# A change to a kernel

A Trainium2 kernel in raw Bass. Each change is traced through the code before it is run; then its result is given, and at the end why.

## The inputs

From the reference program:

~~~python
D_MODEL = 1024
BATCH = 1
SEQ = 256
DEPTH = 2
DEC_BATCH = 8
DEC_SEQ = 4
PAST_LEN = 1024
PAGE_SIZE = 128
N_HEADS = 16
HEAD_DIM = D_MODEL // N_HEADS
KV_HEADS = 4
HEADS_PER_KV = N_HEADS // KV_HEADS
KV_WIDTH = KV_HEADS * HEAD_DIM
ROT_DIM = HEAD_DIM // 4
ROPE_THETA = 500000.0
CMP_BLOCK = 32
SEL_BLOCK = 64
CMP_PER_SEL = SEL_BLOCK // CMP_BLOCK
TOP_N = 8
WINDOW = 512
Q_BLOCK = 64
N_BRANCH = 3
FORCE_BONUS = float(HEADS_PER_KV + 1)
NSA_IN_WIDTH = N_HEADS * HEAD_DIM + 6 * KV_WIDTH + N_BRANCH * N_HEADS
CONV_WIDTH = 3
CONV_DIM = D_MODEL
D_FF = (7 * D_MODEL) // 2
N_EXPERTS = 8
TOP_K = 2
N_ATTN_LAYERS = (DEPTH + 1) // 2
N_CONV_LAYERS = DEPTH // 2
N_DENSE_FFN = (DEPTH + 1) // 2
N_MOE_FFN = DEPTH // 2
EPS = 1e-6
kernel_name = 'nsa_shortconv_moe_hybrid_step'
~~~

The reference program's inputs, by name, type and shape:

~~~text
x_prompt: float32 [1, 256, 1024]
x_sample: float32 [8, 4, 1024]
cache_cmp_kv: float32 [1, 80, 128, 2, 4, 64]
cache_sel_kv: float32 [1, 80, 128, 2, 4, 64]
cache_win_kv: float32 [1, 8, 512, 2, 4, 64]
state_conv: float32 [1, 8, 2, 1024]
page_table: int32 [8, 8]
c_prompt: float32 [1, 1024]
c_sample: float32 [8, 1024]
w_ada: float32 [2, 1024, 6144]
b_ada: float32 [2, 6144]
g_norm_mix: float32 [2, 1024]
g_norm_ffn: float32 [2, 1024]
g_norm_final: float32 [1024]
w_nsa_in: float32 [1, 1024, 2608]
w_nsa_out: float32 [1, 1024, 1024]
w_cmp_k: float32 [1, 32, 64, 64]
pe_cmp_k: float32 [1, 32, 64]
w_cmp_v: float32 [1, 32, 64, 64]
pe_cmp_v: float32 [1, 32, 64]
w_conv_in: float32 [1, 1024, 3072]
w_conv: float32 [1, 3, 1024]
w_conv_out: float32 [1, 1024, 1024]
w_ff_gu: float32 [1, 1024, 7168]
w_ff_down: float32 [1, 3584, 1024]
w_router: float32 [1, 1024, 8]
b_router: float32 [1, 8]
w_moe_gu: float32 [1, 8, 1024, 7168]
w_moe_down: float32 [1, 8, 3584, 1024]
~~~

## The kernel

This version passes the check below. Parts that the changes do not touch are left out, as marked.

~~~python
from contextlib import ExitStack
import concourse.bass as bass
from concourse import mybir
F32 = mybir.dt.float32
F32R = mybir.dt.float32r
I32 = mybir.dt.int32
ALU = mybir.AluOpType
ACT = mybir.ActivationFunctionType
AX = mybir.AxisListType.X
D = 1024
DC = D // 128
SEQ = 256
NB, NT = 8, 4
NTOK = SEQ + NB * NT
HD = 64
FF = 3584
NE = 8
KVW = 256
PROJ = 2560
TAIL = 544
SCALE = HD ** -0.5
BIG = 1.0e30
EPS = 1e-6
RING = 6
SLOT = 2048
SLOTS_E = 128
TILES_E = 42
SPLIT = 3
HALF = SLOT // 2
SPLIT_F = 2
SPLIT_A = 2
TURN_BANK = [3, 4, 5, 7]
TILES_A = 48
TILES_F = 42
SPLIT_AT_F = TILES_A
SPLIT_AT_C = TILES_A + TILES_F
TILES_C = 16
SPLIT_AT_M = SPLIT_AT_C + TILES_C
TOK = [(0, 128), (128, 128), (256, 32)]
CONSTS = [("ident", 128), ("causal", 256), ("rot", 128), ("ckcos", 32), ("cksin", 32), ("tcos", 24), ("tsin", 24),
# ... lines 41 to 43 left out
AT = {}
# ... lines 45 to 48 left out
NCONST = _o
class Count:
    def __init__(self, sem):
        self.sem, self.n = sem, 0
    def inc(self, ins):
        ins.then_inc(self.sem, 1)
        self.n += 1
    def wait(self, eng):
        eng.wait_ge(self.sem, self.n)
def trunk(nc, A, O):
    with ExitStack() as ctx:
        def sb(name, shape, dt=F32):
            return ctx.enter_context(nc.sbuf_tensor(name, shape, dt))
        def sem(name):
            return ctx.enter_context(nc.semaphore(name))
        ps = ctx.enter_context(nc.psum_tensor("ps", [128, 8, 512], F32))
        ring = sb("ring", [128, RING, SLOT])
        con = sb("con", [128, NCONST])
        xT = sb("xT", [128, DC, NTOK])
# ... lines 68 to 70 left out
        def moe_sb(name, shape, dt=F32R):
            return moe_ctx.enter_context(nc.sbuf_tensor(name, shape, dt))
# ... lines 73 to 75 left out
        DT = moe_sb("DT", [128, NTOK])
# ... lines 77 to 83 left out
        small = sb("small", [128, 128])
        pgt = sb("pgt", [1, 64], I32)
        cnti = sb("cnti", [1, 1], I32)
        wr = sb("wr", [128, DC, 8])
        br = sb("br", [128, 8])
        ada_ctx = ExitStack()
        def ada_sb(name, shape, dt=F32R):
            return ada_ctx.enter_context(nc.sbuf_tensor(name, shape, dt))
# ... lines 92 to 101 left out
        def early_sb(name, shape):
            return early.enter_context(nc.sbuf_tensor(name, shape, F32))
        work = early_sb("work", [128, 17472])
        qT = early_sb("qT", [128, 8, SEQ])
        kTp = early_sb("kTp", [128, 2, 2, SEQ])
        qbd = early_sb("qbd", [128, NB, 64])
        kTn = early_sb("kTn", [128, 2, 2, 32])
        vP = early_sb("vP", [128, 3, 560])
# ... lines 110 to 115 left out
        def dense_sb(name, shape, dt=F32R):
            return dense_ctx.enter_context(nc.sbuf_tensor(name, shape, dt))
# ... lines 118 to 125 left out
        def conv_sb(name, shape, dt=F32R):
            return conv_ctx.enter_context(nc.sbuf_tensor(name, shape, dt))
# ... lines 128 to 137 left out
        outN = out_ctx.enter_context(nc.sbuf_tensor("outN", [128, 3, D], F32))
# ... lines 139 to 150 left out
        def C(name, p=128):
            o, w = AT[name]
            return con[0:p, o:o + w]
# ... lines 154 to 172 left out
        TS = work[:, 0:8192].rearrange("p (i b g n) -> p i b g n", i=2, b=2, g=2)
        TW = work[:, 8192:12288].rearrange("p (i b g n) -> p i b g n", i=2, b=2, g=2)
# ... lines 175 to 185 left out
        SSBANK = [2, 6, 0, 0, 6]
        CSBANK = [3, 7]
# ... lines 188 to 190 left out
        selE, cw, pos = [x[:, :, 0:8] for x in (selP, cwP, posP)]
        lg = route[:, 84:108].rearrange("p (t e) -> p t e", t=3)
        mE = route[:, 108:124]
        slotw = route[:, 524:525]
        cur = route[:, 124:140].rearrange("p (a t) -> p a t", a=4)
        rkA = route[:, 140:332].rearrange("p (t j i) -> p t j i", t=3, j=8)
        rkB = route[:, 332:524].rearrange("p (t j i) -> p t j i", t=3, j=8)
        Ssb = attn[:, 0:1536].rearrange("p (i n) -> p i n", i=3)
        PTs = attn[:, 1536:2560].rearrange("p (i n) -> p i n", i=2)
        ScP = attn[:, 2560:2816].rearrange("p (t n) -> p t n", t=2)
        PTc = attn[:, 2816:3072].rearrange("p (t n) -> p t n", t=2)
        SS = attn[:, 0:1632]
        PT = attn[:, 1632:1632 + 1920].rearrange("p (k n) -> p k n", k=15)
        ropet = attn[:, 0:512].rearrange("p (k n) -> p k n", k=4)
        praw = attn[:, 1024:1056].rearrange("p (k n) -> p k n", k=2)
        ckt = attn[:, 1056:1584]
        rank = work[:, 13312:15624].rearrange("p (k t j i) -> p k t j i", k=2, t=4, j=17)
        gtmp = work[:, 15624:15816].rearrange("p (t h b) -> p t h b", t=4, b=3)
        osb = qT[:, 0, 0:128]
        selneg = smp[:, 0:68].rearrange("p (t j) -> p t j", t=4)
        score = smp[:, 68:136].rearrange("p (t j) -> p t j", t=4)
        PcG = smp[:, 136:264].rearrange("p (t n) -> p t n", t=4)
        grow = smp[:, 264:276].rearrange("p (t b) -> p t b", t=4)
        ckP = smp[:, 276:292]
        peb = small[:, 44:46]
        mx4, sm4 = smp[:, 296:300], smp[:, 300:304]
        s_slot = [sem(f"s_slot{i}") for i in range(RING)]
        s_lo_ready = sem("s_lo_ready")
        s_pe_read = sem("s_pe_read")
        s_consts_in = sem("s_consts_in")
        s_rows_in = sem("s_rows_in")
        s_c_in = sem("s_c_in")
        s_x_in = sem("s_x_in")
        s_router_in = sem("s_router_in")
        s_pages_in = sem("s_pages_in")
        s_wbd_clear = sem("s_wbd_clear")
        s_wbd_in = sem("s_wbd_in")
        s_cexp = sem("s_cexp")
        s_cs_split = sem("s_cs_split")
        s_csilu = sem("s_csilu")
        s_rows_turned = sem("s_rows_turned")
        s_rowsT_ready = sem("s_rowsT_ready")
        s_x_turned = sem("s_x_turned")
        s_x_ready = sem("s_x_ready")
        s_mod_ready = sem("s_mod_ready")
        s_sq_ready = sem("s_sq_ready")
        s_ss_done = sem("s_ss_done")
        s_std_ready = sem("s_std_ready")
        s_rstd_ready = sem("s_rstd_ready")
        s_xhat_ready = sem("s_xhat_ready")
        s_h_prompt = sem("s_h_prompt")
        s_h_sample = sem("s_h_sample")
        s_proj_done = sem("s_proj_done")
        s_proj_dve = sem("s_proj_dve")
        s_proj_act = sem("s_proj_act")
# ... lines 246 to 348 left out
        def quarter(w, r0, c0, kcs, width):
            return w[r0:r0 + 128 * kcs, c0:c0 + width].rearrange("(k p) n -> p k n", p=128)
        stream = []
        def pair(w, c0, width=512):
            for h in range(2):
                stream.append([(0, 128, quarter(w, 512 * h, c0, 4, width), 4)])
        ada_at, cmp_at = [], []
        for hh in range(4):
            for q in range(6):
                k = 6 * hh + q
                ada_at += [len(stream), len(stream) + 1]
                pair(A["w_ada"][k // 12], (k % 12) * 512)
                if q < 4:
                    cmp_at.append(len(stream))
                    stream.append(("page", "cmp", 4 * (hh % 2) + q, hh // 2))
        T_NSA = len(stream)
        for ct in range(4):
            pair(A["w_nsa_in"][0], ct * 512)
        stream.append([(0, 128, quarter(A["w_nsa_in"][0], 0, 2560, 8, 48), 8)])
        pair(A["w_nsa_in"][0], 4 * 512)
        T_SEL = len(stream)
        tile_k, tile_v = {}, {}
        for kv, tau in ((0, 0), (0, 1), (1, 0), (0, 2), (1, 1), (0, 3), (1, 2), (1, 3)):
            (tile_k, tile_v)[kv][tau] = len(stream)
            for b in (2 * tau, 2 * tau + 1):
                stream.append(("page", "sel", b, kv))
            stream.append(("win", tau, kv))
        T_WO = len(stream)
        for ch in range(2):
            for gp in range(2):
                w = A["w_nsa_out"][0].rearrange("(g r d) n -> g d r n", g=4, r=4)
                stream.append([(64 * g2, 64, w[2 * gp + g2][:, :, ch * 512:ch * 512 + 512], 4) for g2 in range(2)])
        T_FU = len(stream)
        for j in range(7):
            pair(A["w_ff_gu"][0], j * 512)
            pair(A["w_ff_gu"][0], FF + j * 512)
        T_FD = len(stream)
        for ch in range(2):
            for i in range(7):
                stream.append([(0, 128, quarter(A["w_ff_down"][0], 512 * i, ch * 512, 4, 512), 4)])
        T_CI = len(stream)
        for jt in range(2):
            for wh in range(3):
                pair(A["w_conv_in"][0], wh * 1024 + jt * 512)
        T_CO = len(stream)
        for ch in range(2):
            pair(A["w_conv_out"][0], ch * 512)
        T_MOE = len(stream)
        total = [0] * RING
        need = []
        for n, ent in enumerate(stream):
            q = n % RING
            total[q] += 16 * ({"page": 8, "win": 2}[ent[0]] if isinstance(ent, tuple) else len(ent))
            need.append(total[q])
        freed = []
        n_split = n_read = 0
        for n in range(T_MOE):
            if n in ada_at or n >= T_FU:
                n_split += 1
                freed.append((s_lo_ready, 2 * n_split))
            else:
                n_read += 1
                freed.append((s_pe_read, n_read))
        def wait_tile(pe, n):
            pe.wait_ge(s_slot[n % RING], need[n])
        def wait_expert_tile(eng, e, i):
            q = (T_MOE + i) % RING
            eng.wait_ge(s_slot[q], e * (16 * TILES_E // RING) + (total[q] + 16 * (i // RING + 1)))
        def slot(n, kc=4):
            w = {4: 512, 8: 48}[kc]
            return ring[:, n % RING, 0:kc * w].rearrange("p (k n) -> p k n", k=kc)
        def dst_n(ap):
            n = 1
            for d_ in ap.shape[1:]:
                n *= d_
            return n
        def turned(j, dst):
            np_, n = dst.shape[0], dst_n(dst)
            src = ps[0:np_, TURN_BANK[j % 4] if j < 64 else 4 + (j - 64) % 3, 0:n]
            return src if len(dst.shape) == 2 else src.rearrange("p (k n) -> p k n", n=dst.shape[2])
        J_SEL = 64
        def j_keys(tau):
            return J_SEL + 12 * tau + 4 * max(tau - 1, 0)
        def j_probs(tau):
            return J_SEL + 12 * min(tau + 2, 4) + 4 * tau
        def pages(n):
            return ring[:, n % RING, :].rearrange("p (k n) -> p k n", k=8)
        block = ctx.enter_context(nc.Block())
        @block.sync
        def _(sp):
            sp.dma_start(pgt[:], A["page_table"].rearrange("(o b) p -> o (b p)", o=1)).then_inc(s_pages_in, 16)
            page = {}
            for n, ent in enumerate(stream):
                if n == cmp_at[0]:
                    sp.wait_ge(s_pages_in, 16)
                if isinstance(ent, tuple) and ent[0] == "page":
                    _, kind, b, kv = ent
                    src = A["cache_cmp_kv"] if kind == "cmp" else A["cache_sel_kv"]
                    if kind == "cmp" or kv == 0:
                        page[b] = [sp.value_load(pgt[0:1, b * 8 + j:b * 8 + j + 1], min_val=0, max_val=src.shape[1] - 1)
                                   for j in range(8)]
                if n >= RING:
                    sp.wait_ge(*freed[n - RING])
                if isinstance(ent, tuple) and ent[0] == "page":
                    for j in range(8):
                        sp.dma_start(pages(n)[:, j, :], src[0, bass.ds(page[b][j], 1), :, kv].rearrange("o r g d -> (o r) (g d)")
                                     ).then_inc(s_slot[n % RING], 16)
                    continue
                if isinstance(ent, tuple):
                    _, tau, kv = ent
                    for b2 in range(2):
                        sp.dma_start(pages(n)[:, 4 * b2:4 * b2 + 4, :],
                                     A["cache_win_kv"][0, 2 * tau + b2, :, kv].rearrange("(j p) g d -> p j (g d)", p=128)
                                     ).then_inc(s_slot[n % RING], 16)
                    continue
                for p0, pn, src, kc in ent:
                    sp.dma_start(slot(n, kc)[p0:p0 + pn], src).then_inc(s_slot[n % RING], 16)
            def experts(rnd):
                with sp.Fori(0, NE) as e:
                    for i in range(TILES_E):
                        sp.wait_ge(s_lo_ready, (e + NE * rnd) * (2 * TILES_E) + 2 * (SPLIT_AT_M + i - RING + 1))
                        if i < 28:
                            j, u, h = i // 4, (i // 2) % 2, i % 2
                            src = A["w_moe_gu"][0, bass.ds(e, 1), 512 * h:512 * h + 512,
                                                u * FF + j * 512:u * FF + j * 512 + 512
                                                ].rearrange("o (k p) n -> p (o k) n", p=128)
                            dst = slot(T_MOE + i)
                        else:
                            src = A["w_moe_down"][0, bass.ds(e, 1), 256 * (i - 28):256 * (i - 27), :
                                                  ].rearrange("o (k p) n -> p (o k) n", p=128)
                            dst = ring[:, (T_MOE + i) % RING, :].rearrange("p (k n) -> p k n", k=2)
                        sp.dma_start(dst, src).then_inc(s_slot[(T_MOE + i) % RING], 16)
            experts(0)
            sp.wait_ge(s_count_ready, 1)
            c = sp.value_load(cnti[0:1, 0:1], min_val=0, max_val=NTOK)
            for rnd in (1, 2):
                with sp.If(c > SLOTS_E * rnd):
                    experts(rnd)
        @block.gpsimd
        def _(g):
            g.wait_ge(s_wbd_clear, 1)
            for kv, nm_ in enumerate(("w_cmp_k", "w_cmp_v")):
                for g2 in range(2):
                    g.dma_start(wbd[64 * g2:64 * g2 + 64, kv, :, 64 * g2:64 * g2 + 64],
                                A[nm_][0].rearrange("l d e -> d l e")).then_inc(s_wbd_in, 16)
            n = 0
            g.wait_ge(s_rope_done, 6)
            for o_p, o_s, c0 in ((2, 3, 1024), (4, 5, 1536), (6, None, 2048)):
                g.dma_start(O[o_p][0, 0].rearrange("(t p) k g d -> p t (k g d)", p=128),
                            proj[:, 0:2, c0:c0 + 512]).then_inc(s_stored, 16)
                n += 1
                if o_s is not None:
                    g.dma_start(O[o_s][0].rearrange("b t k g d -> (b t) (k g d)"),
                                proj[0:32, 2, c0:c0 + 512]).then_inc(s_stored, 16)
                    n += 1
                else:
                    for b in range(NB):
                        g.dma_start(O[7][0, b, 508:512].rearrange("t k g d -> t (k g d)"),
                                    proj[4 * b:4 * b + 4, 2, c0:c0 + 512]).then_inc(s_stored, 16)
                        n += 1
            g.wait_ge(s_stored, 16 * n)
            g.sem_inc(s_kv_stored, 1)
            g.wait_ge(s_x_ready, 16)
            g.dma_start(O[7][0, :, 0:508].rearrange("b r k g d -> b (r k g d)"),
                        A["cache_win_kv"][0, :, 4:512].rearrange("b r k g d -> b (r k g d)")).then_inc(s_stored, 16)
            n += 1
            g.wait_ge(s_tail_rows, 2)
            g.dma_start(O[8][0, 0], tailrow[0:2, :]).then_inc(s_stored, 16)
            g.dma_start(O[9][0].rearrange("b j d -> (b j) d"), tailrow[2:18, :]).then_inc(s_stored, 16)
            n += 2
            g.wait_ge(s_stored, 16 * n)
            g.sem_inc(s_tail_stored, 1)
            g.wait_ge(s_final_rows, 6)
            g.dma_start(O[0][0].rearrange("(t p) d -> p t d", p=128), outN[:, 0:2, :]).then_inc(s_stored, 16)
            g.dma_start(O[1].rearrange("b t d -> (b t) d"), outN[0:32, 2, :]).then_inc(s_stored, 16)
            n += 2
            g.wait_ge(s_stored, 16 * n)
        @block.scalar
        def _(a):
            a.dma_start(rowsC[0:8, :], A["c_prompt"].rearrange("s (c p) -> (s c) p", p=128)).then_inc(s_c_in, 16)
            a.dma_start(rowsC[8:72, :], A["c_sample"].rearrange("s (c p) -> (s c) p", p=128)).then_inc(s_c_in, 16)
            a.dma_start(con[:], A["consts"]).then_inc(s_consts_in, 16)
            a.dma_start(rowsA, A["b_ada"].rearrange("l (c p) -> (l c) p", p=128)).then_inc(s_rows_in, 16)
            a.dma_start(rowsB[0:16, :], A["g_norm_mix"].rearrange("l (c p) -> (l c) p", p=128)).then_inc(s_rows_in, 16)
            a.dma_start(rowsB[16:32, :], A["g_norm_ffn"].rearrange("l (c p) -> (l c) p", p=128)).then_inc(s_rows_in, 16)
            a.dma_start(rowsB[32:40, :], A["g_norm_final"].rearrange("(c p) -> c p", p=128)).then_inc(s_rows_in, 16)
            a.dma_start(rowsB[40:64, :], A["w_conv"][0].rearrange("j (c p) -> (j c) p", p=128)).then_inc(s_rows_in, 16)
            for kv, nm_ in enumerate(("pe_cmp_k", "pe_cmp_v")):
                for g2 in range(2):
                    a.dma_start(rowsP[:, kv * 128 + g2 * 64:kv * 128 + g2 * 64 + 64], A[nm_][0]).then_inc(s_rows_in, 16)
            a.dma_start(xrow[:, 0:2, :], A["x_prompt"][0].rearrange("(t p) d -> p t d", p=128)).then_inc(s_x_in, 16)
            a.dma_start(xrow[0:32, 2, :], A["x_sample"].rearrange("b t d -> (b t) d")).then_inc(s_x_in, 16)
# ... lines 541 to 544 left out
            def ada_hi(i):
                n = ada_at[i]
                wait_tile(a, n)
                if i >= SPLIT_A:
                    a.wait_ge(s_tile_done, 2 * (i - SPLIT_A + 1))
                a.activation(ahi[:, i % SPLIT_A, :], ring[:, n % RING, :], ACT.Copy).then_inc(s_split_hi, 2)
            def ffn_hi(i):
                wait_tile(a, T_FU + i)
                if i >= SPLIT_F:
                    a.wait_ge(s_tile_done, 2 * (SPLIT_AT_F + i - SPLIT_F + 1))
                a.activation(fhi[:, i % SPLIT_F, :], ring[:, (T_FU + i) % RING, :], ACT.Copy).then_inc(s_split_hi, 2)
            def conv_hi(i):
                wait_tile(a, T_CI + i)
                if i >= SPLIT_F:
                    a.wait_ge(s_tile_done, 2 * (SPLIT_AT_C + i - SPLIT_F + 1))
                a.activation(chi[:, i % SPLIT_F, :], ring[:, (T_CI + i) % RING, :], ACT.Copy).then_inc(s_split_hi, 2)
            def take(j, dst):
                a.wait_ge(s_bank_turned, j + 1)
                a.activation(dst, turned(j, dst), ACT.Copy).then_inc(s_bank_act, 1)
            def squares(n):
                for c in range(DC):
                    a.wait_ge(s_x_ready, 8 * n + c + 1)
                    if n and c == 0:
                        a.wait_ge(s_h_sample, n)
                    a.activation(nT[:, c, :], xT[:, c, :], ACT.Square).then_inc(s_sq_ready, 1)
            def deviation(n):
                a.wait_ge(s_ss_done, n + 1)
                a.activation(std[:], ps[:, SSBANK[n], 0:NTOK], ACT.Sqrt, bias=C("eps"), scale=1.0 / D).then_inc(s_std_ready, 1)
            def scale_shift(n):
                lay, v = n // 2, 3 * (n % 2)
                a.wait_ge(s_mod_ready, lay + 1)
                for c in range(DC):
                    a.wait_ge(s_xhat_ready, 8 * n + c + 1)
                    a.activation(hT[:, c, 0:SEQ], nT[:, c, 0:SEQ], ACT.Identity, bias=modT[:, lay, v, c, 0:1],
                                 scale=modT[:, lay, v + 1, c, 0:1]).then_inc(s_h_prompt, 1)
            def norm(n):
                squares(n)
                a.wait_ge(s_xhat_ready, 8 * n)
                if n == 1:
                    ffn_hi(0)
                if n == 2:
                    conv_hi(0)
                deviation(n)
                if n < 4:
                    scale_shift(n)
# ... lines 590 to 593 left out
            for hh in range(4):
                for q in range(6):
# ... lines 596 to 599 left out
                    if q < 4:
                        if q == 0 and hh:
                            a.wait_ge(s_cmp_done, hh)
                        for h in range(2):
# ... lines 604 to 607 left out
            def project(ct):
                a.wait_ge(s_proj_done, ct + 1)
                src, dst = ps[:, 3 * (ct % 2) + 1, :], proj[:, 1, ct * 512:ct * 512 + 512]
                for g2 in range(2 if ct < 2 else 1):
                    if ct < 2:
                        ins = a.activation(dst.rearrange("p (r g d) -> p g r d", r=4, g=2)[:, g2],
                                           src.rearrange("p (g r d) -> p g r d", g=2, r=4)[:, g2], ACT.Copy)
                    else:
                        ins = a.activation(dst, src, ACT.Copy)
                ins.then_inc(s_proj_act, 1)
            for ct in range(4):
# ... lines 619 to 623 left out
            a.wait_ge(s_gates_done, 1)
            for t, (_, m) in enumerate(TOK):
                a.activation(vP[0:m, t, 512:560], ps[0:m, 3 + t, 0:48], ACT.Exp, scale=-1.0).then_inc(s_gate_exp, 1)
            project(4)
# ... lines 628 to 631 left out
            def take_keys(tau):
                j = j_keys(tau)
                for b2 in range(2):
                    if tau >= 2:
                        a.wait_ge(s_seq_scores, 2 * (tau - 2) + b2 + 1)
                    for q in range(4):
                        if (j + 4 * b2 + q) % 2 == 0:
                            take(j + 4 * b2 + q, TS[:, tau % 2, b2, q // 2, 512 * (q % 2):512 * (q % 2) + 512])
                for q in range(4):
                    if (j + 8 + q) % 2 == 0:
                        take(j + 8 + q, TW[:, tau % 2, q // 2, q % 2, :])
# ... lines 643 to 663 left out
            for tau in range(4):
                if tau < 3:
                    take_keys(tau + 1)
                a.wait_ge(s_snegmax, tau + 1)
                for k, (lo, hi) in enumerate(((0, 1056), (1056, 1600))):
                    a.activation(SS[:, lo:hi], SS[:, lo:hi], ACT.Exp, bias=small[:, 38 + k:39 + k], scale=SCALE,
                                 accum_out=small[:, 40 + k:41 + k]).then_inc(s_sexp_ready, 1)
# ... lines 671 to 675 left out
            for i in range(1, TILES_F):
                ffn_hi(i)
                if i < 28 and i % 4 == 3:
                    j = i // 4
                    a.wait_ge(s_tile_done, 2 * (SPLIT_AT_F + 4 * j + 2))
# ... lines 681 to 687 left out
            for i in range(1, TILES_C):
                conv_hi(i)
                k = (i - 3) // 2
                if i % 2 == 1 and k in (0, 1, 3, 4):
                    wh, jt = k % 3, k // 3
                    a.wait_ge(s_tile_done, 2 * (SPLIT_AT_C + 2 * k + 2))
# ... lines 694 to 699 left out
            def gathered(g):
                for h in range(2):
                    a.wait_ge(s_gathered, g * 2 + (h + 1))
                    a.activation(actM[:, h, :], ps[:, 2 + h, :], ACT.Copy).then_inc(s_xg_ready, 1)
            def gathered_hi(g):
                for h in range(2):
                    a.wait_ge(s_xg_turned, g * 2 + (h + 1))
                    a.activation(XTh[:, 4 * h:4 * h + 4, :], ps[:, h, :].rearrange("p (c s) -> p c s", c=4),
                                 ACT.Copy).then_inc(s_xt_hi, 1)
            def y_hi(h):
                a.activation(ysh[:], ps[:, 6 + h, :], ACT.Identity, scale=slotw).then_inc(s_y_hi, 1)
# ... lines 711 to 715 left out
            def experts(rnd):
                B = (NE + 1) * rnd
# ... lines 718 to 720 left out
                with a.Fori(0, NE) as e0:
                    e = e0 + NE * rnd
                    for i in range(TILES_E):
                        wait_expert_tile(a, e, i)
                        for p in range(2):
                            c0 = HALF * p
                            a.wait_ge(s_tile_done, e * (2 * TILES_E) + (2 * (SPLIT_AT_M + i - SPLIT) + p + 1))
                            a.activation(whi[:, i % SPLIT, c0:c0 + HALF], ring[:, (T_MOE + i) % RING, c0:c0 + HALF], ACT.Copy
                                         ).then_inc(s_split_hi, 1)
                        if i == 2:
# ... lines 731 to 737 left out
                        if i == 38:
                            gathered_hi(e0 + (B + 1))
                        if i % 4 == 2 and 6 <= i <= 30:
                            j = (i - 6) // 4
                            a.wait_ge(s_tile_done, e * (2 * TILES_E) + 2 * (SPLIT_AT_M + 4 * j + 4))
                            if j:
                                a.wait_ge(s_eact_ready, e * 7 + j)
                            a.activation(siluM[:], ps[:, 2 * (j % 2), :], ACT.Silu).then_inc(s_silu_ready, 1)
                        if i % 4 == 2 and 10 <= i <= 34:
                            j = (i - 10) // 4
                            a.wait_ge(s_eact_turned, e * 7 + (j + 1))
# ... lines 749 to 755 left out
            a.wait_ge(s_count_ready, 1)
            c = a.value_load(cnti[0:1, 0:1], min_val=0, max_val=NTOK)
            for rnd in (1, 2):
                with a.If(c > SLOTS_E * rnd):
# ... lines 760 to 762 left out
        def _(v):
            ch = Count(s_dve_chain)
            def link(ins):
                ch.inc(ins)
                ch.wait(v)
            def ada_lo(i):
                v.wait_ge(s_split_hi, 2 * (i + 1))
                v.tensor_tensor(alo[:, i % SPLIT_A, :], ring[:, ada_at[i] % RING, :], ahi[:, i % SPLIT_A, :].bitcast(F32),
                                ALU.subtract).then_inc(s_lo_ready, 2)
            def take(j, dst):
                v.wait_ge(s_bank_turned, j + 1)
                v.tensor_copy(dst, turned(j, dst)).then_inc(s_bank_dve, 1)
# ... lines 775 to 803 left out
            def normalize(n):
                v.wait_ge(s_std_ready, n + 1)
                v.reciprocal(rstd[:], std[:]).then_inc(s_rstd_ready, 1)
                v.wait_ge(s_rstd_ready, n + 1)
                for c in range(DC):
                    v.tensor_tensor(nT[:, c, :], xT[:, c, :], rstd[:], ALU.mult).then_inc(s_xhat_ready, 1)
                v.wait_ge(s_xhat_ready, 8 * n + 8)
            def sample_scale_shift(n):
                lay, k = n // 2, 3 * (n % 2)
                nS = nT[:, :, SEQ:].rearrange("p c (b t) -> p c b t", t=NT)
                hS = hT[:, :, SEQ:].rearrange("p c (b t) -> p c b t", t=NT)
                for t in range(NT):
                    ins = v.tensor_tensor(nS[:, :, :, t], nS[:, :, :, t], modT[:, lay, k + 1, :, 1:9], ALU.mult)
                link(ins)
                for t in range(NT):
                    ins = v.tensor_tensor(hS[:, :, :, t], nS[:, :, :, t], modT[:, lay, k, :, 1:9], ALU.add)
                ins.then_inc(s_h_sample, 1)
            def norm(n):
                normalize(n)
                if n < 4:
                    sample_scale_shift(n)
            def residual(lay, k, src):
                for c in range(DC):
                    y = src(c)
                    ys = small[:, 64 + 32 * (c % 2):96 + 32 * (c % 2)]
                    v.scalar_tensor_tensor(out=xT[:, c, 0:SEQ], in0=y[:, 0:SEQ], scalar=modT[:, lay, k, c, 0:1],
                                           in1=xT[:, c, 0:SEQ], op0=ALU.mult, op1=ALU.add)
                    link(v.tensor_tensor(ys.rearrange("p (b t) -> p b t", t=NT),
                                         y[:, SEQ:NTOK].rearrange("p (b t) -> p b t", t=NT),
                                         modT[:, lay, k, c, 1:9].unsqueeze(2).to_broadcast([128, NB, NT]), ALU.mult))
                    v.tensor_tensor(xT[:, c, SEQ:], xT[:, c, SEQ:], ys, ALU.add).then_inc(s_x_ready, 1)
            def raw_keys(hh):
                kv, half = hh // 2, hh % 2
                raw = (kraw, vraw)[kv]
                v.wait_ge(s_cmp_done, hh + 1)
                if half == 0:
                    link(v.tensor_copy(peb[:, kv:kv + 1], ps[:, 6, 256:257]))
                v.tensor_scalar(raw[:, half], ps[:, 6, 0:256], peb[:, kv:kv + 1], None, ALU.add).then_inc(s_sraw_ready, 1)
            def rope_cmp(dst, raw, rot, g, n, o):
                co = C("ckcos")[:, 0:n].unsqueeze(1).to_broadcast([128, g, n])
                si = C("cksin")[:, 0:n].unsqueeze(1).to_broadcast([128, g, n])
                f = lambda x: x.rearrange("p (g n) -> p g n", g=g)
                v.tensor_tensor(f(dst), f(raw), co, ALU.mult)
                link(v.tensor_tensor(f(ckt[:, o:o + g * n]), f(rot), si, ALU.mult))
                return v.tensor_tensor(f(dst), f(dst), f(ckt[:, o:o + g * n]), ALU.add)
            normalize(0)
            for hh in range(4):
                for q in range(6):
                    k = 6 * hh + q
                    if q == 1 and hh:
                        raw_keys(hh - 1)
                    if 2 * k + 2 < TILES_A:
# ... lines 856 to 862 left out
                    if q < 4:
                        if q == 0 and hh:
                            v.wait_ge(s_cmp_done, hh)
                        if q == 0 and hh % 2 == 0:
                            v.wait_ge(s_bank_turned, 16 * hh + 1)
                            v.tensor_copy(Tmain[:, :, 256], peT[:, hh // 2, :])
# ... lines 869 to 883 left out
            def project(ct):
                v.wait_ge(s_proj_done, ct + 1)
                for t in (0, 2):
                    m = TOK[t][1]
                    src, dst = ps[0:m, 3 * (ct % 2) + t, :], proj[0:m, t, ct * 512:ct * 512 + 512]
                    if ct < 2:
                        for g2 in range(2):
                            ins = v.tensor_copy(dst.rearrange("p (r g d) -> p g r d", r=4, g=2)[:, g2],
                                                src.rearrange("p (g r d) -> p g r d", g=2, r=4)[:, g2])
                    else:
                        ins = v.tensor_copy(dst, src)
                ins.then_inc(s_proj_dve, 1)
            tc, ts_ = (C(x).rearrange("p (t n) -> p t n", t=3) for x in ("tcos", "tsin"))
            def rope(grp, upto):
                v.wait_ge(s_proj_act, upto)
                v.wait_ge(s_proj_dve, upto)
                for t, (_, m) in enumerate(TOK):
                    if grp == 0:
                        xv = proj[0:m, t, 0:1024].rearrange("p (h d) -> p h d", h=16)
# ... lines 903 to 907 left out
                    else:
                        parts = []
                        for q_, c0 in enumerate((1536, 2048)):
                            xv = proj[0:m, t, c0:c0 + 256].rearrange("p (h d) -> p h d", h=4)
                            tv = [ropet[0:m, i, 32 * q_:32 * q_ + 32].rearrange("p (h n) -> p h n", n=8) for i in range(4)]
                            parts.append((xv[:, :, 0:8], xv[:, :, 8:16], tv,
                                          tc[0:m, t].unsqueeze(1).to_broadcast([m, 4, 8]),
                                          ts_[0:m, t].unsqueeze(1).to_broadcast([m, 4, 8])))
# ... lines 916 to 932 left out
            v.wait_ge(s_gate_exp, 3)
            for t, (_, m) in enumerate(TOK):
                gv = vP[0:m, t, 512:560]
                link(v.tensor_scalar_add(gv, gv, 1.0))
                link(v.reciprocal(gv, gv))
            for t, (_, m) in enumerate(TOK):
                v.tensor_copy(vP[0:m, t, 0:256], proj[0:m, t, 1792:2048])
                ins = v.tensor_copy(vP[0:m, t, 256:512], proj[0:m, t, 2304:2560])
            ins.then_inc(s_vp_ready, 1)
            v.wait_ge(s_pcmp_done, 1)
            v.tensor_scalar(praw[:, 0], ps[:, 6, 0:16], peb[:, 0:1], None, ALU.add)
            v.tensor_scalar(praw[:, 1], ps[:, 6, 16:32], peb[:, 1:2], None, ALU.add).then_inc(s_craw_ready, 1)
            for i in range(12):
                v.wait_ge(s_qk_prompt, i + 1)
# ... lines 947 to 967 left out
            def take_keys(tau):
                j = j_keys(tau)
                for b2 in range(2):
                    if tau >= 2:
                        v.wait_ge(s_seq_scores, 2 * (tau - 2) + b2 + 1)
                    for q in range(4):
                        if (j + 4 * b2 + q) % 2 == 1:
                            take(j + 4 * b2 + q, TS[:, tau % 2, b2, q // 2, 512 * (q % 2):512 * (q % 2) + 512])
                for q in range(4):
                    if (j + 8 + q) % 2 == 1:
                        take(j + 8 + q, TW[:, tau % 2, q // 2, q % 2, :])
# ... lines 979 to 1038 left out
                    link(v.tensor_tensor(rank[:, 1, t], rank[:, 1, t], C("before").rearrange("p (j i) -> p j i", j=17), ALU.mult))
# ... lines 1040 to 1046 left out
            for i in range(35):
# ... lines 1048 to 1061 left out
                if 1 <= i < 33:
# ... lines 1063 to 1072 left out
                    v.tensor_tensor(Sv, Sv, rg.unsqueeze(2).to_broadcast([128, 2, w]), ALU.mult).then_inc(s_probs_ready, 1)
                if i >= 3 and (i - 3) % 2 == 1:
                    u = i - 3
                    t, c = u // 16, (u % 16) // 2
# ... lines 1077 to 1079 left out
            for tau in range(4):
# ... lines 1081 to 1098 left out
                v.tensor_scalar(SS[:, 0:1056], SS[:, 0:1056], small[:, 42:43], None, ALU.mult)
                v.tensor_scalar(SS[:, 1056:1600], SS[:, 1056:1600], small[:, 43:44], None, ALU.mult).then_inc(s_group_probs, 1)
                if tau:
                    v.wait_ge(s_group_pv, tau)
# ... lines 1103 to 1116 left out
            def from_wo(c):
                v.wait_ge(s_wo_done, c + 1)
                return ps[:, c % 6, :]
# ... lines 1120 to 1122 left out
            def ffn_lo(i):
                v.wait_ge(s_split_hi, 2 * (SPLIT_AT_F + i + 1))
                v.tensor_tensor(flo[:, i % SPLIT_F, :], ring[:, (T_FU + i) % RING, :], fhi[:, i % SPLIT_F, :].bitcast(F32),
                                ALU.subtract).then_inc(s_lo_ready, 2)
# ... lines 1127 to 1144 left out
            def from_dn(c):
                v.wait_ge(s_tile_done, 2 * (SPLIT_AT_F + 28 + 7 * (c // 4 + 1)))
                return ps[:, c, :]
            residual(0, 5, from_dn)
            norm(2)
            def conv_lo(i):
                v.wait_ge(s_split_hi, 2 * (SPLIT_AT_C + i + 1))
                v.tensor_tensor(clo[:, i % SPLIT_F, :], ring[:, (T_CI + i) % RING, :], chi[:, i % SPLIT_F, :].bitcast(F32),
                                ALU.subtract).then_inc(s_lo_ready, 2)
# ... lines 1154 to 1164 left out
            for c in range(DC):
# ... lines 1166 to 1168 left out
                B = 4 * (k % 2) + c % 4
# ... lines 1170 to 1198 left out
            def from_co(c):
                v.wait_ge(s_tile_done, 2 * (SPLIT_AT_C + 12 + 2 * (c // 4) + 2))
                return ps[:, c, :]
# ... lines 1202 to 1260 left out
            def gathered_lo(g):
                for h in range(2):
                    v.wait_ge(s_xt_hi, g * 2 + (h + 1))
                    v.tensor_tensor(XTl[:, 4 * h:4 * h + 4, :], ps[:, h, :].rearrange("p (c s) -> p c s", c=4),
                                    XTh[:, 4 * h:4 * h + 4, :].bitcast(F32), ALU.subtract).then_inc(s_xt_lo, 1)
            def add_share(g, c):
                v.wait_ge(s_share_done, g * 8 + (c + 1))
                v.tensor_tensor(yacc[:, c, :], yacc[:, c, :], ps[:, 6 if c < 4 else 6 + c % 2, 0:NTOK], ALU.add
                                ).then_inc(s_share_added, 1)
            def y_lo(g, h):
                v.wait_ge(s_y_hi, g * 2 + (h + 1))
                v.scalar_tensor_tensor(out=ysl[:], in0=ps[:, 6 + h, :], scalar=slotw, in1=ysh[:].bitcast(F32),
                                       op0=ALU.mult, op1=ALU.subtract).then_inc(s_y_lo, 1)
            def experts(rnd):
                L = 3 if rnd else 2
                B = (NE + 1) * rnd
# ... lines 1277 to 1342 left out
        def _(pe):
            ident = C("ident")
            def mm(out, l, r, k, n, **kw):
                return pe.matmul(out, l, r, start=(k == 0), stop=(k == n - 1), **kw)
# ... lines 1347 to 1363 left out
            def norm(n):
                for c in range(DC):
                    if n and c == 0:
                        pe.wait_ge(s_std_ready, n)
                    pe.wait_ge(s_sq_ready, 8 * n + c + 1)
                    ins = mm(ps[:, SSBANK[n], 0:NTOK], C("ones"), nT[:, c, :], c, DC)
                ins.then_inc(s_ss_done, 1)
            def h_ready(n):
                pe.wait_ge(s_h_prompt, 8 * (n + 1))
                pe.wait_ge(s_h_sample, n + 1)
            def turn_mod(k):
                pe.wait_ge(s_modrow, k + 1)
                if k == 0:
                    pe.wait_ge(s_std_ready, 1)
                if k == 12:
                    pe.wait_ge(s_mod_ready, 1)
                for b in range(4):
                    o = ((k % 12) * 4 + b) * 9
                    ins = mm(ps[:, 2, o:o + 9], modrow[:, 128 * b:128 * b + 128], C("fold", 18), 0, 1)
                ins.then_inc(s_mod_turned, 1)
# ... lines 1384 to 1399 left out
            def bank_free():
                j = jb[0]
                jb[0] += 1
                back = 4 if j < J_SEL else 3
                if j >= J_SEL + 3 or 4 <= j < J_SEL:
                    q = j - back
                    pe.wait_ge(s_bank_act if q % 2 == 0 else s_bank_dve, q // 2 + 1)
                return TURN_BANK[j % 4] if j < J_SEL else 4 + (j - J_SEL) % 3
            def copied():
                pe.wait_ge(s_bank_act, (jb[0] + 1) // 2)
                pe.wait_ge(s_bank_dve, jb[0] // 2)
            def turn_cache(t):
                n = cmp_at[t]
                wait_tile(pe, n)
                for h in range(2):
                    for gp in range(2):
                        bk = bank_free()
                        for j in range(4):
                            ins = pe.transpose(ps[:, bk, 128 * j:128 * j + 128],
                                               pages(n)[:, 4 * h + j, 128 * gp:128 * gp + 128], ident)
                        ins.then_inc(s_bank_turned, 1)
                pe.wait_ge(s_bank_turned, jb[0])
                pe.sem_inc(s_pe_read, 1)
# ... lines 1423 to 1598 left out
            def turn_out(tau):
                pe.wait_ge(s_osb_ready, tau + 1)
                pe.transpose(ps[:, 7, 128:256], osb, ident).then_inc(s_osb_turned, 1)
# ... lines 1602 to 1677 left out
            def wo_bank(ch):
                def f(b):
                    c = 4 * ch + b
                    if c >= 6:
                        pe.wait_ge(s_x_ready, 8 + c - 5)
                    return ps[:, c % 6, 0:NTOK]
                return f
# ... lines 1685 to 1687 left out
            def split_mm(out, hi, lo, xh, xl, first, last):
                pe.matmul(out, hi, xh, start=first, stop=False)
                pe.matmul(out, hi, xl, start=False, stop=False)
                return pe.matmul(out, lo, xh, start=False, stop=last)
            def w_block(hi, lo, i, k, b):
                c0 = 512 * k + 128 * b
                return hi[:, i % SPLIT_F, c0:c0 + 128], lo[:, i % SPLIT_F, c0:c0 + 128]
# ... lines 1695 to 1761 left out
            ins.then_inc(s_logits_done, 1)
            def to_tokens(src, base):
                for i in range(6):
                    t, h = i // 2, i % 2
                    t0, m = TOK[t]
                    for q in range(4):
                        ins = pe.transpose(ps[0:m, i, 128 * q:128 * q + 128], src[:, 4 * h + q, t0:t0 + m], ident)
                    ins.then_inc(s_rows_done, 1)
# ... lines 1770 to 1781 left out
            def gather(g):
                pe.wait_ge(s_gather_ready, g + 1)
                for h in range(2):
                    for t, (_, m) in enumerate(TOK):
                        for k, part in enumerate((hNh, hNl)):
                            ins = pe.matmul(ps[:, 2 + h, :], Dm[0:m, t, :], part[0:m, t, 512 * h:512 * h + 512],
                                            start=t == 0 and k == 0, stop=t == 2 and k == 1)
                    ins.then_inc(s_gathered, 1)
            def turn_gathered(g):
                for h in range(2):
                    pe.wait_ge(s_xg_ready, g * 2 + (h + 1))
                    for c in range(4):
                        ins = pe.transpose(ps[:, h, 128 * c:128 * c + 128], actM[:, h, 128 * c:128 * c + 128], ident)
                    ins.then_inc(s_xg_turned, 1)
            def share(g, c):
                if c % 4 == 0:
                    pe.wait_ge(s_y_lo, g * 2 + (c // 4 + 1))
                if c:
                    pe.wait_ge(s_share_added, g * 8 + (c if c < 5 else c - 1))
                out = ps[:, 6 if c < 4 else 6 + c % 2, 0:NTOK]
                pe.matmul(out, ysh[:, 128 * (c % 4):128 * (c % 4) + 128], DT[:], start=True, stop=False)
                pe.matmul(out, ysl[:, 128 * (c % 4):128 * (c % 4) + 128], DT[:], start=False, stop=True).then_inc(s_share_done, 1)
            def experts(rnd):
                B = (NE + 1) * rnd
# ... lines 1806 to 1809 left out
                    def split_wait(i, p):
                        pe.wait_ge(s_lo_ready, e * (2 * TILES_E) + (2 * (SPLIT_AT_M + i) + p + 1))
                    def turn(j):
                        pe.wait_ge(s_eact_ready, e * 7 + (j + 1))
                        if j >= 2:
                            pe.wait_ge(s_eactT_lo, e * 7 + (j - 1))
                        for q in range(4):
                            ins = pe.transpose(ps[:, 4 + j % 2, 128 * q:128 * q + 128],
                                               actM[:, j % 2, 128 * q:128 * q + 128], ident)
                        ins.then_inc(s_eact_turned, 1)
# ... lines 1820 to 1937 left out
_INS = ["x_prompt", "x_sample", "cache_cmp_kv", "cache_sel_kv", "cache_win_kv", "state_conv", "page_table", "c_prompt",
# ... lines 1939 to 1941 left out
_OUTS = [(1, 256, 1024), (8, 4, 1024), (1, 1, 256, 2, 4, 64), (1, 8, 4, 2, 4, 64), (1, 1, 256, 2, 4, 64),
         (1, 8, 4, 2, 4, 64), (1, 1, 256, 2, 4, 64), (1, 8, 512, 2, 4, 64), (1, 1, 2, 1024), (1, 8, 2, 1024)]
def kernel(**inputs):
# ... lines 1945 to 1948 left out
    arrays, A = {}, {}
    for name in _INS + ["consts"]:
        a = constants() if name == "consts" else _np.ascontiguousarray(inputs[name])
        arrays[f"in_{name}"] = a
        A[name] = nc.dram_tensor(f"in_{name}", a.shape, mybir.dt.from_np(a.dtype), kind="ExternalInput").ap()
    O = [nc.dram_tensor(f"out_{i}", sh, F32, kind="ExternalOutput").ap() for i, sh in enumerate(_OUTS)]
# ... lines 1955 to 1958 left out
~~~

## The check

Each version is built for the chip and then run in the instruction-level simulator with its race detector on. The run must end, and the outputs must be finite and agree with the reference within bounds. A version can fail by a data race, a semaphore race, a deadlock, NaN or inf, wrong values, a read of memory that it has not written, or a refusal by the build. The simulator fills memory that was never written with NaN and refuses most reads of bytes that still belong to an earlier tile. The race detector takes semaphore waits and drains, with what follows from them, as order. Queue order serves between TensorE's matmuls and transposes, except in the row-tile case below; on another engine it does not order a compute instruction's write after an earlier compute instruction's read, whatever the distance. It also counts as data races, when nothing orders them, two engines on one PSUM bank and 32-partition quadrant, reads included; two matmuls from different row tiles of one tiling mode into one bank and quadrant; and two Pool instructions in which different Q7 cores both read or both write the same 16 partitions, the cores being counted from each operand's start partition. A wait on an engine's compute instruction covers its earlier compute instructions. Most reads of SBUF or PSUM bytes last written under another tensor's name are refused, padding included.

## Change 1, to the kernel above

~~~diff
--- before.py
+++ after.py
@@ -215,6 +215,7 @@
         peb = small[:, 44:46]
         mx4, sm4 = smp[:, 296:300], smp[:, 300:304]
         s_slot = [sem(f"s_slot{i}") for i in range(RING)]
+        s_values_in = [sem(f"s_values_in{t}") for t in range(4)]
         s_lo_ready = sem("s_lo_ready")
         s_pe_read = sem("s_pe_read")
         s_consts_in = sem("s_consts_in")
@@ -398,6 +399,9 @@
         need = []
         for n, ent in enumerate(stream):
             q = n % RING
+            if isinstance(ent, tuple) and ent[:2] == ("page", "sel") and ent[3]:
+                need.append(None)
+                continue
             total[q] += 16 * ({"page": 8, "win": 2}[ent[0]] if isinstance(ent, tuple) else len(ent))
             need.append(total[q])
         freed = []
@@ -410,7 +414,10 @@
                 n_read += 1
                 freed.append((s_pe_read, n_read))
         def wait_tile(pe, n):
-            pe.wait_ge(s_slot[n % RING], need[n])
+            if need[n] is None:
+                pe.wait_ge(s_values_in[stream[n][2] // 2], 256)
+            else:
+                pe.wait_ge(s_slot[n % RING], need[n])
         def wait_expert_tile(eng, e, i):
             q = (T_MOE + i) % RING
             eng.wait_ge(s_slot[q], e * (16 * TILES_E // RING) + (total[q] + 16 * (i // RING + 1)))
@@ -437,21 +444,19 @@
         @block.sync
         def _(sp):
             sp.dma_start(pgt[:], A["page_table"].rearrange("(o b) p -> o (b p)", o=1)).then_inc(s_pages_in, 16)
-            page = {}
             for n, ent in enumerate(stream):
                 if n == cmp_at[0]:
                     sp.wait_ge(s_pages_in, 16)
+                if isinstance(ent, tuple) and ent[:2] == ("page", "sel") and ent[3]:
+                    continue
+                if n >= RING:
+                    sp.wait_ge(*freed[n - RING])
                 if isinstance(ent, tuple) and ent[0] == "page":
                     _, kind, b, kv = ent
                     src = A["cache_cmp_kv"] if kind == "cmp" else A["cache_sel_kv"]
-                    if kind == "cmp" or kv == 0:
-                        page[b] = [sp.value_load(pgt[0:1, b * 8 + j:b * 8 + j + 1], min_val=0, max_val=src.shape[1] - 1)
-                                   for j in range(8)]
-                if n >= RING:
-                    sp.wait_ge(*freed[n - RING])
-                if isinstance(ent, tuple) and ent[0] == "page":
                     for j in range(8):
-                        sp.dma_start(pages(n)[:, j, :], src[0, bass.ds(page[b][j], 1), :, kv].rearrange("o r g d -> (o r) (g d)")
+                        pg = sp.value_load(pgt[0:1, b * 8 + j:b * 8 + j + 1], min_val=0, max_val=src.shape[1] - 1)
+                        sp.dma_start(pages(n)[:, j, :], src[0, bass.ds(pg, 1), :, kv].rearrange("o r g d -> (o r) (g d)")
                                      ).then_inc(s_slot[n % RING], 16)
                     continue
                 if isinstance(ent, tuple):
@@ -508,6 +513,15 @@
                         n += 1
             g.wait_ge(s_stored, 16 * n)
             g.sem_inc(s_kv_stored, 1)
+            for at, ent in enumerate(stream):
+                if isinstance(ent, tuple) and ent[:2] == ("page", "sel") and ent[3]:
+                    pg = [g.value_load(pgt[0:1, ent[2] * 8 + j:ent[2] * 8 + j + 1], min_val=0,
+                                       max_val=A["cache_sel_kv"].shape[1] - 1) for j in range(8)]
+                    g.wait_ge(*freed[at - RING])
+                    for j in range(8):
+                        g.dma_start(pages(at)[:, j, :],
+                                    A["cache_sel_kv"][0, bass.ds(pg[j], 1), :, 1].rearrange("o r g d -> (o r) (g d)")
+                                    ).then_inc(s_values_in[ent[2] // 2], 16)
             g.wait_ge(s_x_ready, 16)
             g.dma_start(O[7][0, :, 0:508].rearrange("b r k g d -> b (r k g d)"),
                         A["cache_win_kv"][0, :, 4:512].rearrange("b r k g d -> b (r k g d)")).then_inc(s_stored, 16)
~~~

### Trace

1. The hunks in order.
 - Four semaphores `s_values_in[t]` are added.
 - The `need` loop appends `None` for each entry `("page","sel",b,1)` and leaves `total[q]` alone.
 - `wait_tile` waits `s_values_in[b // 2] >= 256` for those entries.
 - SP drops the `page` dictionary, skips those entries, waits `freed` first, and loads one page number before each DMA.
 - Pool gets a loop after `s_kv_stored`: eight value loads from `pgt`, a wait on `freed[at - RING]`, then eight DMAs into `pages(at)`.

2. Positions. Relative to `T_SEL`, the groups of three tiles are k0 at 0, k1 at 3, v0 at 6, k2 at 9, v1 at 12, k3 at 15, v2 at 18 and v3 at 21. Value pages are therefore at 6, 7, 12, 13, 18, 19, 21 and 22, and the window tiles at 8, 14, 20 and 23 stay with SP. The tests `ent[:2]` run only on tuples, since `isinstance` comes first, so list entries are not touched.

3. Is 256 reachable, and does it mean both pages have landed? For tau = 0, `ent[2] // 2` is 0 for b = 0 and b = 1. Two pages of eight DMAs at 16 each give 256 in total. The wait is for the whole sum, so no partial mix of completions can meet it. The Trainium skill's DMA page says an intermediate count does not tell which bytes have landed; only the full sum is used here. Tau = 3 (b = 6, 7) is alike, and nothing else increments these semaphores.

4. The first page of a pair now also waits for the second. Could the second page need the first to be read? Page 7 waits on `freed[T_SEL+1]`, a k0 tile. Page 13 waits on `freed[T_SEL+7]`, 19 on `freed[T_SEL+13]`, and 22 on `freed[T_SEL+16]`, a k3 tile. Each such tile lies before the pair it feeds: 7 before 12, 13 before 18, 16 before 21. The counts of `s_pe_read` are given in stream order, so no pair waits on itself.

5. Does Pool reach its loop early enough, or does PE wait for Pool while Pool waits for PE? Pool first passes `s_wbd_clear`, then `s_rope_done >= 6`, then `s_stored` for its own stores. The ropes use `proj` from the projection tiles, which precede `T_SEL` in the stream. The stores need no value page. `g.sem_inc(s_kv_stored, 1)` still stands before the loop, so whoever waits on it is not held by the new waits. After the loop comes `s_x_ready >= 16`, which needs the output projection; by then Pool has issued every value page, with waits no later than `freed[T_SEL+16]`. No cycle appears. SP does not stop at a skipped entry, so tile 8 is fetched on `freed[T_SEL+2]`.

6. The slots. Tile 6 sits in the slot of tile 0. Pool's `g.wait_ge(*freed[at - RING])` puts its write after PE's reads of tile 0. PE waited for tile 0's DMA before those reads, so the old write is ordered too. The next user is tile 12, Pool again, after `freed[T_SEL+6]`. For the middle pair, tile 18 waits on `freed[T_SEL+12]`. For the last pair, tile 21 follows SP's tile 15, and SP's tile 27 waits on `freed[T_SEL+21]`, after PE has waited for 256 of `s_values_in[3]`. An SP write therefore follows Pool's landed write. All these `freed` entries are `s_pe_read` counts, because the indices are below `T_FU` and not in `ada_at`. `turn_keys` and parts of the reading code are left out; the places of their increments are not guessed at.

7. Is `s_slot` still consistent? SP adds nothing for skipped tiles and `total[q]` adds nothing, so `need` of later tiles in the slot equals the real sum. `wait_expert_tile` uses the same `total`. An SP increment for tile n+6 comes after `freed[n]`, hence after PE's wait on the older value, even where one or more skipped tiles lie between. No wait can be met by a later tile.

8. The new read of `pgt` by Pool has no wait on `s_pages_in` beside it. Who orders it? SP executes `sp.wait_ge(s_pages_in, 16)` before the first compressed page DMA. That DMA raises `s_slot`; PE waits for it in `turn_cache`, long before the projections. PE's `s_proj_done` is awaited by DVE in `project`, and DVE then ropes, giving `s_rope_done`, which Pool awaits. The ropes stand behind `v.wait_ge(s_proj_dve, upto)` and `s_proj_act`. The chain is made of waits alone, so the `pgt` write precedes the Pool loads under its own name. Nothing printed writes `pgt` again.

9. Page numbers and registers. On Pool, eight loads at columns `b*8 + j` precede eight DMAs; the list is rebuilt for the next page, so about sixteen values live at most. The earlier SP code held eight lists of eight, 64 values. On SP, `pg` is used by the very next DMA. Bounds use `A["cache_sel_kv"].shape[1] - 1`, and the source slice with final index 1 is what `kv` was. `src` on SP is set in the same branch that uses it, and `kind` still selects the cache.

10. Is the DMA legal from Pool? Source and destination are both float32, so there is no cast, no transpose and no PSUM. The destination `[128, 256]` steps partitions in dim 0. Per DMA there are 128 rows of 1 KiB, about eight pairs per engine; the skill's DMA page gives direct DMAs from GpSimd as ordinary software-generated ones. Its warning that the shared port can stall descriptor writing concerns time only. Pool runs no compute instruction in the printed block, and its value loads all read partition 0, so no two Q7 cores meet on one set of partitions.

11. Names and limits. The store counter `n` in Pool's block is not overwritten, because the loop uses `at`; the later `16 * n` sums hold, as the new DMAs do not touch `s_stored`. The four semaphores join a list whose length is partly left out; the limit is the 256 on the core, of which some are reserved, and the omitted declaration lines are too few to come near it. No SBUF is added.

12. Weighing. No fault was met. The riskiest new access is Pool's unguarded-looking read of `pgt`, closed by `sp.wait_ge(s_pages_in, 16)` through the page DMA, PE, DVE and `g.wait_ge(s_rope_done, 6)`. Next is Pool's write into the ring, closed by `g.wait_ge(*freed[at - RING])`. What remains open is any omitted line that uses `need` directly. The forecast is that the version passes.

Verdict before the run: it passes the check (chance of passing: 83 in 100).

### Result

The version passed the check. It also gave the right result on a Trainium2 chip.

## Why change 1 passed

A near version deadlocked:

~~~text
DeadlockException: Deadlock detected!
simulate(): machine quiescent with 59 timeline(s) still parked — deadlock:
  core 0 I-17038: parked on SemWait { wait: SyncWait { sync_type: semaphore, id: 205, ant_name: Some("s_sel_ready"), wait_mode: sem_ge_imm, wait_value: Some(1), wait_reg: None }, receive_overhead_ns: 29 }
  core 0 I-20445: parked on SemWait { wait: SyncWait { sync_type: semaphore, id: 114, ant_name: Some("s_lo_ready"), wait_mode: sem_ge_reg, wait_value: None, wait_reg: Some("SP_tmp_3213") }, receive_overhead_ns: 0 }
[cut]
~~~

From that version to this one:

~~~diff
--- before.py
+++ after.py
@@ -216,5 +216,5 @@
         mx4, sm4 = smp[:, 296:300], smp[:, 300:304]
         s_slot = [sem(f"s_slot{i}") for i in range(RING)]
-        s_values_in = [sem(f"s_values_in{b}") for b in range(NB)]
+        s_values_in = [sem(f"s_values_in{t}") for t in range(4)]
         s_lo_ready = sem("s_lo_ready")
         s_pe_read = sem("s_pe_read")
@@ -416,5 +416,5 @@
         def wait_tile(pe, n):
             if need[n] is None:
-                pe.wait_ge(s_values_in[stream[n][2]], 128)
+                pe.wait_ge(s_values_in[stream[n][2] // 2], 256)
             else:
                 pe.wait_ge(s_slot[n % RING], need[n])
@@ -514,13 +514,13 @@
             g.wait_ge(s_stored, 16 * n)
             g.sem_inc(s_kv_stored, 1)
-            for n, ent in enumerate(stream):
+            for at, ent in enumerate(stream):
                 if isinstance(ent, tuple) and ent[:2] == ("page", "sel") and ent[3]:
                     pg = [g.value_load(pgt[0:1, ent[2] * 8 + j:ent[2] * 8 + j + 1], min_val=0,
                                        max_val=A["cache_sel_kv"].shape[1] - 1) for j in range(8)]
-                    g.wait_ge(*freed[n - RING])
+                    g.wait_ge(*freed[at - RING])
                     for j in range(8):
-                        g.dma_start(pages(n)[:, j, :],
+                        g.dma_start(pages(at)[:, j, :],
                                     A["cache_sel_kv"][0, bass.ds(pg[j], 1), :, 1].rearrange("o r g d -> (o r) (g d)")
-                                    ).then_inc(s_values_in[ent[2]], 16)
+                                    ).then_inc(s_values_in[ent[2] // 2], 16)
             g.wait_ge(s_x_ready, 16)
             g.dma_start(O[7][0, :, 0:508].rearrange("b r k g d -> b (r k g d)"),
~~~

The easiest place to break was Pool's store counter `n`. Pool counts its stores in `n`, and the new loop over `stream` stands between those counts and two later `g.wait_ge(s_stored, 16 * n)`. The passing line `for at, ent in enumerate(stream):` leaves `n` alone. It is 13 after the key and value stores, 14 after the window copy and 16 after the tail rows, so the wait asks for 256, which those sixteen DMAs reach.

The near version wrote `for n, ent in enumerate(stream):`. The stream has 161 entries, so `n` ends at 160, becomes 163, and the wait asks for 2608 while at most 256 can come. `g.sem_inc(s_tail_stored, 1)` is then never executed. The rule comes from the code: a Python loop variable overwrites the counter.

The message shows waits on `s_sel_ready` and `s_lo_ready`, not Pool's own wait. Likely these are stalled behind `s_tail_stored`; its waiter is in left-out lines. The other difference, eight semaphores at 128 against four at 256, cannot hang: eight DMAs of 16 make 128, sixteen make 256.

The remaining risks are closed by `g.wait_ge(*freed[at - RING])` for the ring and, for `pgt`, by the wait chain that ends in `g.wait_ge(s_rope_done, 6)`.

The trace in hindsight. The forecast was right. Step 11 decided it against the near version: "The store counter `n` in Pool's block is not overwritten", though step 12 ranked the `pgt` read as riskiest and left the counter out. Steps 2, 4 and 6 recount correctly. Step 11's "too few to come near it" on semaphores was a guess at left-out lines; the near run prints id 205 for `s_sel_ready`, and the passing build settles only that the list fits. Step 6 rested on left-out increments in the reading code, and step 8 on the partly left-out rope. The pass settles both for the simulator, and shows that no omitted use of `need` breaks.

To carry over. When a loop is inserted between the increments of a Python counter and a wait computed from it, check that the loop variable does not reuse the counter's name, and recount the wait against the increments that can arrive.
